# A change to a kernel

A Trainium2 kernel in Tile. Each change is traced through the code before it is run; then its result is given, and at the end why.

## The inputs

From the reference program:

~~~python
D_MODEL = 2048
BATCH = 1
SEQ = 256
DEPTH = 1
HY_WIDTH = D_MODEL // 2
ATT_WIDTH = D_MODEL - HY_WIDTH
HY_ORDER = 2
HY_SHORT = 3
HY_EMB = 33
HY_BANDS = (HY_EMB - 1) // 2
HY_FFN = 64
HY_DIRS = 2
HY_TARGET = 1e-2
HY_FAST_DECAY = 0.3
HY_SLOW_DECAY = 1.5
HEAD_DIM = 128
N_HEADS = ATT_WIDTH // HEAD_DIM
N_KV_HEADS = 2
Q_PER_KV = N_HEADS // N_KV_HEADS
KV_WIDTH = N_KV_HEADS * HEAD_DIM
ROPE_THETA = 10000.0
ROPE_AXIS_DIM = HEAD_DIM // 2
GRID_W = 64
Q_BLOCK = 128
IN_WIDTH = (HY_ORDER + 1) * HY_WIDTH + ATT_WIDTH + 2 * KV_WIDTH
N_EXPERTS = 16
EXPERT_FF = 1536
CAPACITY_FACTOR = 2
NORM_EPS = 1e-6
DN_ALPHA = (2 * DEPTH) ** 0.25
DN_BETA = (8 * DEPTH) ** -0.25
kernel_name = "hymba_hyena_gqa_axial_ec_moe_deepnorm"
~~~

The reference program's inputs, by name, type and shape:

~~~text
x: float32 [1, 256, 2048]
w_in: float32 [2048, 4608]
b_in: float32 [4608]
hy_conv_w: float32 [3, 3072]
hy_conv_b: float32 [3072]
hy_ffn_w1: float32 [33, 64]
hy_ffn_b1: float32 [64]
hy_sin_f1: float32 [64]
hy_ffn_w2: float32 [64, 64]
hy_ffn_b2: float32 [64]
hy_sin_f2: float32 [64]
hy_ffn_w3: float32 [64, 4096]
hy_decay: float32 [2, 2, 1024]
hy_skip: float32 [2, 1024]
q_norm: float32 [128]
k_norm: float32 [128]
g_hy: float32 [1024]
g_attn: float32 [1024]
w_out: float32 [2048, 2048]
ln1_g: float32 [2048]
ln1_b: float32 [2048]
w_router: float32 [2048, 16]
b_router: float32 [16]
w_gate: float32 [16, 2048, 1536]
w_up: float32 [16, 2048, 1536]
w_down: float32 [16, 1536, 2048]
ln2_g: float32 [2048]
ln2_b: float32 [2048]
~~~

## The kernel

This version passes the check below. Parts that the changes do not touch are left out, as marked.

~~~python
import itertools
import math
from contextlib import ExitStack
import numpy as np
import concourse.bass as bass
import concourse.tile as tile
from concourse import mybir
F32 = mybir.dt.float32
FR = mybir.dt.float32r
AF = mybir.ActivationFunctionType
ALU = mybir.AluOpType
AX = mybir.AxisListType
D = 2048
L = 256
KD = D // 128
HW = 1024
NCT = HW // 128
NH = 8
E = 16
FF = 1536
CAP = 32
EPS = 1e-6
ALPHA = 2.0 ** 0.25
SLOT = 3072
OUT_CHUNKS = [(0, 384), (384, 384), (768, 384), (1152, 384), (1536, 256), (1792, 256)]
# ... lines 26 to 37 stand in the diff
    i = np.arange(128)
    tau = i + 0.5
    k = np.stack([i, 255 - i])
    th = 2.0 * math.pi * (k + 0.5) / 512.0
    ang = tau[:, None, None] * th[None]
# ... lines 43 to 48 left out
    f4 = np.float32
    inv = f4(1.0) / (f4(10000.0) ** (np.arange(0, 64, 2, dtype=f4) / f4(64)))
    tok = np.arange(L)
    rang = np.concatenate([(tok // 64).astype(f4)[:, None] * inv, (tok % 64).astype(f4)[:, None] * inv], 1)
    rc, rs = np.cos(rang), np.sin(rang)
    rc2 = np.concatenate([rc, rc], 1).reshape(2, 128, 128).transpose(1, 0, 2)
    rs2 = np.concatenate([-rs, rs], 1).reshape(2, 128, 128).transpose(1, 0, 2)
    t = np.linspace(0.0, 1.0, L, dtype=f4)
    nt = -t[l]
    mix = [cf, sf, fc, fs, ic, si, nt, rc2, rs2]
    mix = np.concatenate([m.reshape(128, -1).astype(f4) for m in mix], 1)
    w = f4(2.0 * math.pi) * np.arange(L, dtype=f4)[:, None] / f4(L)
    f = np.linspace(1e-4, 15, 16, dtype=f4)[None]
    emb = np.concatenate([t[:, None], np.cos(f * w), -np.sin(f * w)], 1).astype(f4)
    embt = emb[l.T.reshape(-1)].T
    sel = np.zeros((128, 16), f4)
# ... lines 65 to 71 stand in the diff
    n = {k: np.asarray(v) for k, v in i.items()}
    x = n["x"].reshape(L, D)
    o = {}
    o["mixc"], embt, o["base"] = constants()
    o["xt"] = c(x.T.reshape(KD, 128, L).transpose(1, 0, 2))
    o["xr"] = c(x.reshape(2, 128, D).transpose(1, 0, 2))
    dei = np.concatenate([np.arange(0, 128, 2), np.arange(1, 128, 2)])
    cols = []
    qo, ko, vo = 3 * HW, 3 * HW + 1024, 3 * HW + 1280
    cols += [ko + dei, ko + 128 + dei, vo + np.arange(128), vo + 128 + np.arange(128)]
    cols += [qo + h * 128 + dei for h in range(NH)]
    qkv = np.concatenate(cols)
    hy = np.concatenate([j * HW + ct * 128 + np.arange(128) for ct in range(NCT) for j in range(3)])
    perm = np.concatenate([hy, qkv])
    w = n["w_in"][:, perm].reshape(2, 8, 128, 12, 384)
    o["win"] = c(w.transpose(3, 0, 2, 1, 4).reshape(12, 2, 128, SLOT))
    o["bqkv"] = c(n["b_in"][qkv].reshape(1, 1536))
    hp = np.zeros((128, NCT, 18), np.float32)
    for j in range(3):
        s = slice(j * HW, (j + 1) * HW)
        hp[:, :, 5 * j] = n["b_in"][s].reshape(NCT, 128).T
        for m in range(3):
            hp[:, :, 5 * j + 1 + m] = n["hy_conv_w"][m, s].reshape(NCT, 128).T
        hp[:, :, 5 * j + 4] = n["hy_conv_b"][s].reshape(NCT, 128).T
    for m in range(2):
# ... lines 97 to 104 stand in the diff
    nrm = []
    for g in (n["q_norm"], n["k_norm"]):
        nrm += [g[0::2], g[1::2], g[1::2], g[0::2]]
    o["nrm"] = c(np.concatenate(nrm).reshape(1, 512))
    ffn = np.concatenate([n["hy_ffn_w2"], n["hy_ffn_b1"][:, None], n["hy_sin_f1"][:, None],
                          n["hy_ffn_b2"][:, None], n["hy_sin_f2"][:, None]], 1)
    o["ffn"] = c(np.concatenate([ffn, ffn], 0))
    o["emb"] = c(np.concatenate([embt, n["hy_ffn_w1"]], 1))
    w3 = n["hy_ffn_w3"].reshape(64, 4, NCT, 128).transpose(2, 0, 1, 3).reshape(NCT, 64, 512)
    o["w3"] = c(np.concatenate([w3, w3], 1))
    o["dec"] = c(n["hy_decay"].reshape(4, NCT, 128).transpose(1, 0, 2).reshape(NCT, 1, 512))
    wo = n["w_out"].reshape(2, 8, 128, D)
    o["wo"] = c(np.concatenate([wo[:, :, :, a:a + b].transpose(0, 2, 1, 3).reshape(2, 128, 8 * b)
# ... lines 118 to 120 left out
    o["w_down"] = c(n["w_down"].reshape(E, 12, 128, 8, 256).transpose(0, 3, 2, 1, 4).reshape(E, 8, 128, SLOT))
    o["rows"] = c(np.stack([n["ln1_g"], n["ln1_b"], n["ln2_g"], n["ln2_b"]]).reshape(1, 4 * D))
    return o
ORDER = ["mixc", "base", "xt", "xr", "win", "bqkv", "par", "nrm", "ffn", "emb", "w3", "dec", "wo",
         "w_gate", "w_up", "w_down", "rows"]
def body(tc, a, out, upto=None):
    nc = tc.nc
    V, S, G, T, Q = nc.vector, nc.scalar, nc.gpsimd, nc.tensor, nc.sync
    main = ExitStack()
    def bcast(ap, n, off=0):
        return bass.AP(tensor=ap.tensor, offset=ap.offset + off, ap=[[0, 128], [1, n]])
    per = main.enter_context(tc.tile_pool(name="per", bufs=1, side="left"))
    ring_a = main.enter_context(tc.tile_pool(name="ra", bufs=RA, side="left"))
# ... lines 134 to 141 stand in the diff
    def slot(dt=F32):
        p = rings[state["n"] % len(rings)]
        state["n"] += 1
        return p.tile([128, SLOT], dt, name="w", tag="w")
    def bank(shape, tag="m"):
# ... lines 147 to 165 stand in the diff
    G.memset(nb, 1.0)
    def rsqrt(o, v, shape):
        G.tensor_tensor(o, v, mh[:, 0:1].to_broadcast(shape) if len(shape) == 2 else
                        mh[:, None, 0:1].to_broadcast(shape), op=ALU.pow)
    warm = wk.tile([128, 512], F32, name="warm", tag="dc", bufs=1)
    G.memset(warm, 0.0)
    pw = bank([128, 512])
# ... lines 173 to 179 stand in the diff
    xh = big(FR).rearrange("p (k t) -> p k t", t=L)
    xl = big(FR).rearrange("p (k t) -> p k t", t=L)
    wt = {}
    def load_win(i):
        wt[i] = []
        for h in range(2):
            t = slot()
            Q.dma_start(t, a["win"][i, h])
            wt[i].append(t)
    def xload(k, n, tag, bufs):
        s = wk.tile([128, 256 * n], F32, name="xs", tag=tag, bufs=bufs)
        Q.dma_start(s, a["xt"][:, k:k + n, :].rearrange("p k t -> p (k t)"))
# ... lines 192 to 207 left out
    Q.dma_start(emb, a["emb"])
    Q.dma_start(ffn, a["ffn"])
# ... lines 210 to 212 left out
    w0.append(slot())
    wpart(1, 0, 2)
    xload(12, 4, "pm", 1)
    wpart(1, 2, 2)
    wt[0] = w0
    Q.dma_start(par, a["par"])
# ... lines 219 to 234 stand in the diff
        for cst in PI2:
            V.scalar_tensor_tensor(t, r, -cst, t, op0=ALU.mult, op1=ALU.add)
        V.tensor_scalar(t, t, 3.1415925, -3.1415925, op0=ALU.min, op1=ALU.max)
        S.activation(dst, t, AF.Sin)
    def filter_mlp():
        p1 = bank([128, 128])
# ... lines 241 to 255 stand in the diff
    def rope_tables():
        rcs = wk.tile([128, 2, 2, 128], F32, name="rcs", tag="t2", bufs=1)
        Q.dma_start(rcs.rearrange("p z a b -> p (z a b)"), a["mixc"][:, 1538:2050])
        nrm = wk.tile([128, 512], F32, name="nrm", tag="w3", bufs=2)
        Q.dma_start(nrm, bcast(a["nrm"], 512))
        for m in range(2):
# ... lines 262 to 271 stand in the diff
    rsq = pa.tile([128, 2, NH], F32, name="rsq")
    nrsq = pa.tile([128, 2, NH], F32, name="nrsq")
    qts = {}
    def units(srcs, n, per_unit, mm):
        todo = [(t, u) for t in srcs for u in range(per_unit)]
# ... lines 277 to 287 left out
    def qkv_proj(i, box):
        ts = wt.pop(NCT + i)
        ps = [bank([128, 512], f"ip{t}") for t in range(2)]
        box.extend(ps)
        def mm(kp, h, l):
            for kk in range(2):
                k = 2 * kp + kk
                c = slice(kk * 384, (kk + 1) * 384)
                for t in range(2):
                    ts_ = slice(t * 128, (t + 1) * 128)
                    o = ps[t][:, :384]
                    T.matmul(o, xh[:, k, ts_], h[:, c], start=k == 0, stop=False)
                    T.matmul(o, xl[:, k, ts_], h[:, c], start=False, stop=False)
# ... lines 301 to 309 stand in the diff
                V.tensor_tensor(vt[:, t, i, :], ps[t][:, vs], bq[:, vs], op=ALU.add)
# ... lines 311 to 322 stand in the diff
        heads = [0, 1] if i == 0 else [0, 1] if i == 1 else [2, 3, 4] if i == 2 else [5, 6, 7]
        if m == 0:
            hs = slice(heads[0], heads[0] + n)
            V.tensor_scalar(rsq[:, :, hs], r[:, :, :n], 128.0 ** -0.5, None, op0=ALU.mult)
# ... lines 327 to 334 stand in the diff
            for z in range(2):
                V.tensor_tensor(tb[:, :n, z * 64:(z + 1) * 64], raw[:, t, :n, (1 - z) * 64:(2 - z) * 64],
                                tabs[:, m, 1, t, None, z * 64:(z + 1) * 64].to_broadcast([128, n, 64]),
                                op=ALU.mult)
            V.tensor_tensor(ta[:, :n], ta[:, :n], tb[:, :n], op=ALU.add)
# ... lines 340 to 346 stand in the diff
            for t in range(2):
                T.transpose(pt[:, t * 128:(t + 1) * 128], rot[t][:, j, :], ident)
# ... lines 349 to 355 stand in the diff
        yield
        live = []
        while gens or live:
            if gens:
                live.append(gens.pop(0))
            for g in list(live):
                if next(g, None) is None:
                    live.remove(g)
            yield
    def attend(h):
        kv = h // 4
        qT = qts.pop(h)
# ... lines 368 to 377 stand in the diff
        V.reciprocal(st[:, :, 3], st[:, :, 2])
        for t in range(2):
            V.tensor_scalar(p[:, t, :], p[:, t, :], st[:, t, 3:4], None, op0=ALU.mult)
        yield True
        pt = bank([128, 2, L])
# ... lines 383 to 406 stand in the diff
        w3 = wk.tile([128, 512], F32, name="w3", bufs=2)
        Q.dma_start(w3, a["w3"][ct])
# ... lines 409 to 419 stand in the diff
            V.tensor_tensor(hw, hw, ph[z], op=ALU.mult)
            if z == 0:
                G.memset(hw[0:1, 256:512], 0.0)
# ... lines 423 to 429 stand in the diff
                T.matmul(pe[:, p_, :], tb_[:, p_, :], pm[:, z, p_, :], start=True, stop=True)
            ev = wk.tile([128, 2, 128], F32, name="ev", bufs=1)
            S.activation(ev.rearrange("p a b -> p (a b)"), pe[:, 0, :], AF.Copy)
            od = pe[:, 1, :].rearrange("p (a b) -> p a b", a=2)
            V.tensor_tensor(gt[:, :, z, 0, :], od, ev, op=ALU.add)
            if z == 0:
                V.tensor_tensor(gt[:, :, z, 1, :], ev, od, op=ALU.subtract)
            else:
                V.tensor_tensor(gt[:, :, z, 1, :], od, ev, op=ALU.subtract)
        done.add(ct)
    def conv(u, cti, o, dcol, y):
        cs = wk.tile([128, 2, 128], F32, name="cs", bufs=2)
        V.tensor_tensor(cs[:, 0, :], u[:, 128:256], u[:, 127::-1], op=ALU.add)
        V.tensor_tensor(cs[:, 1, :], u[:, 128:256], u[:, 127::-1], op=ALU.subtract)
        yield
        pt = bank([128, 2, 128])
        for z in range(2):
            T.transpose(pt[:, z, :], cs[:, z, :], ident)
        ct = wk.tile([128, 2, 128], F32, name="cst", bufs=2)
# ... lines 449 to 487 left out
    def hy_mix(ct, os_):
        us = []
        for j in range(3):
            pd = wk.tile([128, L + 2], F32, name="pd", bufs=2)
            G.memset(pd[:, 0:L + 2:L + 1], 0.0)
            cc = lambda m: hp[:, ct, 5 * j + m:5 * j + m + 1]
            S.activation(pd[:, 1:L + 1], os_[j], AF.Identity, bias=cc(0))
            u = wk.tile([128, L], F32, name=f"u{j}", bufs=2)
            S.activation(u, pd[:, 1:L + 1], AF.Identity, bias=cc(4), scale=cc(2))
            V.scalar_tensor_tensor(u, pd[:, 0:L], cc(1), u, op0=ALU.mult, op1=ALU.add)
            V.scalar_tensor_tensor(u, pd[:, 2:L + 2], cc(3), u, op0=ALU.mult, op1=ALU.add)
            us.append(u)
        y = wk.tile([128, L], F32, name="y", bufs=1)
        yield from conv(us[0], ct, 0, hp[:, ct, 15:16], y)
        V.tensor_tensor(us[1], us[1], y, op=ALU.mult)
        y = wk.tile([128, L], F32, name="y", bufs=1)
# ... lines 504 to 511 stand in the diff
        else:
            sq = wk.tile([128, L], F32, name="sqy", bufs=1)
            G.tensor_tensor(sq, y, y, op=ALU.mult)
            G.tensor_tensor(sqh, sqh, sq, op=ALU.add)
        if ct == NCT - 1:
            token_rms(sqh, 0)
    def token_rms(sq, z):
        pr = bank([128, 2])
        for t in range(2):
# ... lines 521 to 526 stand in the diff
        for g in list(side):
            if next(g, True):
                side.remove(g)
    def first_filters():
        yield
        yield from filter_mlp()
        yield from filters(0)
    for i in range(NCT + 4):
        if i == 1:
            Q.dma_start(wt[1][1], a["win"][1, 1])
        elif i:
            load_win(i)
        if i == NCT - 1:
            rope_tables()
        if i < NCT:
            side.append(first_filters() if i == 0 else filters(i))
        box = []
        for _ in hy_proj(i, box) if i < NCT else qkv_proj(i - NCT, box):
            tick()
# ... lines 546 to 570 stand in the diff
        pc = bank([128, 2, E])
        T.matmul(pc.rearrange("p z e -> p (z e)"), ones.to_broadcast([128, 128]), gs.rearrange("p z e -> p (z e)"),
                 start=True, stop=True)
        V.tensor_copy(rb[:, 0, :], pc[:, 0, :])
        V.tensor_tensor(rb[:, 1, :], pc[:, 1, :], br, op=ALU.add)
    bs = per.tile([128, 2, 8, 6], F32, name="bs")
    pls = []
    def out_proj(half, c0, cn, ps):
        t_ = slot()
# ... lines 580 to 601 stand in the diff
                V.tensor_copy(rt, pt)
            yield
# ... lines 604 to 616 stand in the diff
        for t in range(2):
            T.matmul(pls[1][:, t, :], lt[:, t * 128:(t + 1) * 128], sel, start=t == 0, stop=False,
                     skip_group_check=True)
    for half in (0, 1):
        for ci, (c0, cn) in enumerate(OUT_CHUNKS):
            if half == 1 and ci == 0:
                while side:
# ... lines 624 to 635 stand in the diff
            if half == 1:
                while side:
                    tick()
                side.append(route_chunk(c0, cn) if ci < len(OUT_CHUNKS) - 2 else itertools.chain(
                    route_chunk(c0, cn), route_fold() if ci < len(OUT_CHUNKS) - 1 else ()))
                for q in range(c0 // 256, (c0 + cn) // 256):
                    for t in range(2):
                        V.bn_stats(bs[:, t, q, :], res[:, t, q * 256:(q + 1) * 256])
    while side:
        tick()
# ... lines 646 to 671 stand in the diff
    S.activation(aff, aff, AF.Exp)
    V.tensor_reduce(sm[:, :, 1], aff, axis=AX.X, op=ALU.add)
    V.reciprocal(sm[:, :, 2], sm[:, :, 1])
    V.tensor_tensor(aff, aff, sm[:, :, 2:3].to_broadcast([128, 2, E]), op=ALU.mult)
    for q in range(4):
        for t in range(2):
# ... lines 678 to 694 stand in the diff
    src = pf
    for i in range(4):
        V.max(m8[:, 8 * i:8 * i + 8], src)
        if i < 3:
            V.match_replace(at, m8[:, 8 * i:8 * i + 8], src, -1.0)
            src = at
    V.tensor_scalar(gtm, pf, m8[:, 31:32], None, op0=ALU.is_gt, op1=ALU.add, accum_out=nq)
    V.tensor_scalar(eqm, pf, m8[:, 31:32], None, op0=ALU.is_equal)
    V.tensor_tensor_scan(cg, gtm, gtm, 0.0, op0=ALU.add, op1=ALU.bypass)
# ... lines 704 to 710 stand in the diff
        T.matmul(psl[:, t, :], cg[:, ts_], ident[:E, :E], start=True, stop=False)
        T.matmul(psl[:, t, :], ce[:, ts_], ident[:E, :E], start=False, stop=True)
# ... lines 713 to 719 stand in the diff
    onehot(0, psl)
    V.tensor_copy(slt, psl)
    xgs = {}
    gb = None
    n_exp = E if upto is None else int(upto)
    def gather(g, k):
# ... lines 726 to 732 stand in the diff
            T.matmul(pt, xn[:, t, k * 128:(k + 1) * 128],
                     ohs[g][:, t].rearrange("p e c -> p (e c)"), start=t == 0, stop=t == 1)
        if k % 2:
# ... lines 736 to 751 stand in the diff
    accs = []
# ... lines 753 to 759 stand in the diff
            for t in range(2):
                V.tensor_tensor(acc[:, t, cs], xn[:, t, cs], p, op=ALU.mult)
# ... lines 762 to 779 stand in the diff
                    T.matmul(p[32 * j:32 * j + 32, :384], xg[:, k, c0:c0 + CAP],
# ... lines 781 to 796 stand in the diff
        g4 = pm_.tile([128, 2, 4, CAP], F32, name="g4", bufs=1)
        pt = bank([128, L])
        for t in range(2):
            V.tensor_scalar(g4[:, t], ohs[e // EG][:, t, e % EG, None, :].to_broadcast([128, 4, CAP]), aff[:, t, e:e + 1], None,
                            op0=ALU.mult)
            T.transpose(pt[:, t * 128:(t + 1) * 128], g4[:, t].rearrange("p q c -> p (q c)"), ident)
        sc = pm_.tile([128, L], F32, name="sc", bufs=2)
        S.activation(sc, pt, AF.Copy)
        if e == 0:
            init_acc()
# ... lines 807 to 813 stand in the diff
        for n in range(8):
            w = slot()
            pieces = [(0, 128), (128, 256)] if last and n == 7 else [(0, 256)]
            for a0, a1 in pieces:
                c3 = lambda v: v.rearrange("p (b c) -> p b c", c=256)[:, :, a0:a1]
                if len(pieces) > 1:
                    Q.dma_start(c3(w), c3(a["w_down"][e, n]))
                else:
                    Q.dma_start(w, a["w_down"][e, n])
                py = bank([128, L])[:, :a1 - a0]
                for c in range(3):
                    for j in range(4):
                        T.matmul(py[32 * j:32 * j + 32, :], hT[:, c, 32 * j:32 * j + 32], c3(w)[:, 3 * j + c, :],
# ... lines 827 to 829 left out
                po = bank([128, 2, L])[:, :, :a1 - a0]
# ... lines 831 to 834 left out
                if last:
                    for t in range(2):
                        V.bn_stats(bs2[:, t, n + (a0 > 0), :], acc[:, t, ds_])
                    if a1 < 256 or n < 7:
                        V.tensor_tensor(acc[:, :, ds_], acc[:, :, ds_], gb[:, None, ds_].to_broadcast([128, 2, a1 - a0]),
                                        op=ALU.mult)
            if e % EG == EG - 1 and e + 1 < E:
                for k in (2 * n, 2 * n + 1):
                    gather(e // EG + 1, k)
    for e in range(n_exp):
        if e == n_exp - 1:
            room = big().rearrange("p (z d) -> p z d", d=D)
# ... lines 847 to 878 stand in the diff
    for t in range(2):
# ... lines 880 to 886 stand in the diff
def _close(*st):
    for s in st:
        s.close()
def kernel(**inputs):
# ... lines 891 to 904 left out
~~~

## The check

Each version is built for the chip and then run in the instruction-level simulator with its race detector on. The run must end, and the outputs must be finite and agree with the reference within bounds. A version can fail by a data race, a semaphore race, a deadlock, NaN or inf, wrong values, a read of memory that it has not written, or a refusal by the build. The simulator fills memory that was never written with NaN and refuses most reads of bytes that still belong to an earlier tile. Tile gives a tile its slot at its first write; tiles of one tag take their slots in the order in which the code first writes them, while other ready work may be reordered; a deadlock over slots is found when the kernel is built.

## Change 1, to the kernel above

~~~diff
--- before.py
+++ after.py
@@ -26,12 +26,24 @@
 EG = 2
 MAGIC = 12582912.0
 KL = OUT_CHUNKS[-1][0] // 128
-RA, RB, RC_ = 3, 6, 3
+RA = 3
+RB = 4
+RD = 4
+RC_ = 2
 NSPLIT = 4
 AHEAD = 2
+XCI = 3
+XH = 0
+PRE = (0, 1, 2)
+AHD = (0,)
 FSTEP = 3
+F0 = 0
+F1 = 1
+F2 = 1
 EXTRA = 4
-HOT1, HOT2, HOT3 = 4, 6, 4
+Y2 = 2
+HOT1 = 4
+HOT2 = 14
 WARM = 3
 PI2 = [6.28125, 0.0019350051879882812, 3.0199159819e-07]
 def constants():
@@ -65,7 +77,7 @@
     for g in range(4):
         sel[32 * g + np.arange(16), np.arange(16)] = 1.0
     base = np.concatenate([np.eye(128, dtype=f4), sel, np.tile(np.arange(1, 33, dtype=f4), (128, 1)),
-                           np.ones((128, 1), f4)], 1)
+                           np.ones((128, 1), f4), np.full((128, 1), ALPHA, f4)], 1)
     return np.ascontiguousarray(mix), np.ascontiguousarray(embt), np.ascontiguousarray(base)
 def layout(i):
     c = np.ascontiguousarray
@@ -97,8 +109,7 @@
         hp[:, :, 15 + m] = n["hy_skip"][m].reshape(NCT, 128).T
     hp[:, :, 17] = n["g_hy"].reshape(NCT, 128).T
     ln = lambda v: v.reshape(KD, 128).T
-    wr = np.zeros((128, KD, 32), np.float32)
-    wr[:, :, :E] = n["w_router"].reshape(KD, 128, E).transpose(1, 0, 2)
+    wr = n["w_router"].reshape(KD, 128, E).transpose(1, 0, 2)
     o["par"] = c(np.concatenate([ln(n["ln1_g"]), ln(n["ln1_b"]), wr.reshape(128, -1),
                                  np.broadcast_to(n["b_router"], (128, E)), n["g_attn"].reshape(NH, 128).T,
                                  hp.reshape(128, -1)], 1))
@@ -134,8 +145,9 @@
     s1b = ExitStack()
     pb = s1b.enter_context(tc.tile_pool(name="pb", bufs=1, side="left"))
     s1a = ExitStack()
-    pa = s1a.enter_context(tc.tile_pool(name="pa", bufs=1, side="right"))
-    wk = s1a.enter_context(tc.tile_pool(name="wk", bufs=2, side="right"))
+    pa = s1a.enter_context(tc.tile_pool(name="pa", bufs=1, side="left"))
+    s1h = ExitStack()
+    wk = s1h.enter_context(tc.tile_pool(name="wk", bufs=2, side="right"))
     psum = main.enter_context(tc.tile_pool(name="psum", bufs=2, space=bass.MemoryType.PSUM))
     rings = [ring_a]
     state = {"n": 0}
@@ -147,19 +159,18 @@
         return psum.tile(shape, F32, name=tag, tag=tag, bufs=4 if tag == "m" else 2)
     def big(dt=F32):
         return per.tile([128, 4096], dt, name="big", tag="big", bufs=2)
-    def dump(t, cols):
-        Q.dma_start(out.rearrange("b s d -> (b s) d")[:t.shape[0], :cols], t)
-    base = per.tile([128, 177], F32, name="base")
-    par = per.tile([128, 712], F32, name="par")
+    base = per.tile([128, 178], F32, name="base")
+    par = per.tile([128, 456], F32, name="par")
     ident = base[:, 0:128]
     sel = base[:, 128:144]
     iota = base[:, 144:176]
     ones = base[:, 176:177]
+    alpha = base[:, 177:178]
     g1, b1 = par[:, 0:16], par[:, 16:32]
-    wr = par[:, 32:544].rearrange("p (k e) -> p k e", e=32)
-    br = par[:, 544:560]
-    g_att = par[:, 560:568]
-    hp = par[:, 568:712].rearrange("p (c n) -> p c n", n=18)
+    wr = par[:, 32:288].rearrange("p (k e) -> p k e", e=E)
+    br = par[:, 288:304]
+    g_att = par[:, 304:312]
+    hp = par[:, 312:456].rearrange("p (c n) -> p c n", n=18)
     mh = per.tile([128, 8], F32, name="mh")
     V.memset(mh, -0.5)
     nb = per.tile([128, 2, 2], F32, name="nb")
@@ -173,7 +184,7 @@
     for _ in range(WARM):
         T.matmul(pw, warm[:, :128], warm, start=True, stop=True)
     emb = wk.tile([33, 320], F32, name="emb", tag="w3", bufs=2)
-    ffn = pa.tile([128, 68], F32, name="ffn")
+    ffn = wk.tile([128, 68], F32, name="ffn", bufs=1)
     pre = wk.tile([128, 8], F32, name="pre", tag="y", bufs=1)
     V.memset(pre, 0.0)
     S.activation(pre, pre, AF.Sin)
@@ -219,16 +230,16 @@
     w1 = [slot(), slot()]
     Q.dma_start(w1[0], a["win"][1, 0])
     Q.dma_start(base, a["base"])
-    mixc = pa.tile([128, 1538], F32, name="mixc")
+    mixc = wk.tile([128, 1538], F32, name="mixc", bufs=1)
     Q.dma_start(mixc, a["mixc"][:, 0:1538])
     wt[1] = w1
     tab = lambda n: mixc[:, n * 256:(n + 1) * 256].rearrange("p (a b) -> p a b", a=2)
     CF, SF, FC, FS, IC, IS = [tab(n) for n in range(6)]
     NT = mixc[:, 1536:1538]
-    h2 = pa.tile([128, 128], F32, name="h2")
-    def sine(dst, ps, b, f):
-        t = wk.tile([128, 128], F32, name="sa", tag="hw", bufs=2)
-        r = wk.tile([128, 128], F32, name="sb", tag="hw", bufs=2)
+    h2 = wk.tile([128, 2, 128], FR, name="h2", bufs=1)
+    def sine(dst, ps, b, f, n):
+        t = wk.tile([128, n], F32, name="sa", tag="hw", bufs=2)
+        r = wk.tile([128, n], F32, name="sb", tag="hw", bufs=2)
         V.tensor_scalar(t, ps, b, f, op0=ALU.add, op1=ALU.mult)
         V.tensor_scalar(r, t, 1.0 / (2.0 * math.pi), MAGIC, op0=ALU.mult, op1=ALU.add)
         V.tensor_scalar(r, r, -MAGIC, None, op0=ALU.add)
@@ -241,15 +252,20 @@
         for z in range(2):
             T.matmul(p1[64 * z:64 * z + 64, :], emb[:, 256:320], emb[:, 128 * z:128 * z + 128], start=True, stop=True)
         h1 = wk.tile([128, 128], F32, name="h1", tag="dc", bufs=1)
-        sine(h1, p1, ffn[:, 64:65], ffn[:, 65:66])
-        yield
-        yield
-        yield
-        p2 = bank([128, 128])
+        sine(h1, p1, ffn[:, 64:65], ffn[:, 65:66], 128)
+        yield
+        yield
+        yield
+        p2 = bank([128, 2, 128])
         for z in range(2):
             zs = slice(64 * z, 64 * z + 64)
-            T.matmul(p2[zs, :], ffn[zs, 0:64], h1[zs, :], start=True, stop=True)
-        sine(h2, p2, ffn[:, 66:67], ffn[:, 67:68])
+            for q in range(2):
+                T.matmul(p2[64 * q:64 * q + 64, z, :], ffn[zs, 0:64], h1[zs, :], start=True, stop=True)
+        hf = wk.tile([128, 256], F32, name="hf", tag="sqy", bufs=1)
+        sine(hf, p2.rearrange("p z l -> p (z l)"), ffn[:, 66:67], ffn[:, 67:68], 256)
+        hr = h2.rearrange("p z l -> p (z l)")
+        S.activation(hr, hf, AF.Copy)
+        V.tensor_tensor(hr[64:128], hf[64:128], hr[64:128].bitcast(F32), op=ALU.subtract)
         yield
         yield
     tabs = pa.tile([128, 2, 2, 2, 128], F32, name="tabs")
@@ -262,10 +278,10 @@
             for z, tb_ in enumerate((rcs[:, 0], rcs[:, 1])):
                 gsl = nrm[:, (2 * m + z) * 128:(2 * m + z + 1) * 128]
                 G.tensor_tensor(tabs[:, m, z], tb_, gsl[:, None, :].to_broadcast([128, 2, 128]), op=ALU.mult)
-    mxh = pb.tile([128, KD, L], FR, name="mxh")
-    mxl = pb.tile([128, KD, L], FR, name="mxl")
-    sqa = pb.tile([128, L], F32, name="sqa")
-    sqh = pb.tile([128, L], F32, name="sqh")
+    mxh = [p.tile([128, KD // 2, L], FR, name="mxh") for p in (pa, pb)]
+    mxl = [p.tile([128, KD // 2, L], FR, name="mxl") for p in (pa, pb)]
+    sqa = pa.tile([128, L], F32, name="sqa")
+    sqh = pa.tile([128, L], F32, name="sqh")
     rr = per.tile([128, 2, 2], F32, name="rr")
     kT = pa.tile([128, 2, L], F32, name="kT")
     vt = pa.tile([128, 2, 2, 128], F32, name="vt")
@@ -301,9 +317,9 @@
                     T.matmul(o, xh[:, k, ts_], l[:, c], start=False, stop=k == KD - 1)
         yield from units(ts, 768, 4, mm)
     def qkv_post(i, ps):
-        bq = wk.tile([128, 384], F32, name="bq", bufs=1)
+        bq = pa.tile([128, 384], F32, name="bq", bufs=1)
         Q.dma_start(bq, bcast(a["bqkv"], 384, i * 384))
-        raw = wk.tile([128, 2, 3, 128], F32, name="raw", bufs=1)
+        raw = pa.tile([128, 2, 3, 128], F32, name="raw", bufs=1)
         for t in range(2):
             if i < 2:
                 vs = slice(256, 384) if i == 0 else slice(0, 128)
@@ -311,12 +327,12 @@
             qs = slice(0, 256) if i == 0 else slice(128, 384) if i == 1 else slice(0, 384)
             n = (qs.stop - qs.start) // 128
             V.tensor_tensor(raw[:, t, :n].rearrange("p h d -> p (h d)"), ps[t][:, qs], bq[:, qs], op=ALU.add)
-        ss = wk.tile([128, 2, 3], F32, name="ss", bufs=2)
+        ss = pa.tile([128, 2, 3], F32, name="ss", bufs=2)
         for t in range(2):
             for j in range(n):
-                jk = wk.tile([128, 128], F32, name="jk", tag="sqy", bufs=1)
+                jk = pa.tile([128, 128], F32, name="jk", bufs=1)
                 S.activation(jk, raw[:, t, j], AF.Square, accum_out=ss[:, t, j:j + 1])
-        r = wk.tile([128, 2, 3], F32, name="r", bufs=2)
+        r = pa.tile([128, 2, 3], F32, name="r", bufs=2)
         V.tensor_scalar(ss[:, :, :n], ss[:, :, :n], 1.0 / 128.0, EPS, op0=ALU.mult, op1=ALU.add)
         rsqrt(r[:, :, :n], ss[:, :, :n], [128, 2, n])
         m = 1 if i == 0 else 0
@@ -327,8 +343,8 @@
             V.tensor_scalar(nrsq[:, :, hs], r[:, :, :n], -(128.0 ** -0.5), None, op0=ALU.mult)
         rot = [None, None]
         for t in range(2):
-            ta = wk.tile([128, 3, 128], F32, name="ta", bufs=2)
-            tb = wk.tile([128, 3, 128], F32, name="tb", bufs=1)
+            ta = pa.tile([128, 3, 128], F32, name="ta", bufs=2)
+            tb = pa.tile([128, 3, 128], F32, name="tb", bufs=1)
             rot[t] = ta
             G.tensor_tensor(ta[:, :n], raw[:, t, :n], tabs[:, m, 0, t, None, :].to_broadcast([128, n, 128]),
                             op=ALU.mult)
@@ -340,7 +356,8 @@
             if m == 1:
                 for j in range(2):
                     V.tensor_scalar(ta[:, j], ta[:, j], r[:, t, j:j + 1], None, op0=ALU.mult)
-        yield
+        for _ in range(Y2):
+            yield
         gens = []
         for j in range(n):
             pt = bank([128, L])
@@ -349,7 +366,7 @@
             if m == 1:
                 dst = kT[:, j, :]
             else:
-                dst = wk.tile([128, L], F32, name="qT", bufs=3)
+                dst = pa.tile([128, L], F32, name="qT", bufs=3)
                 qts[heads[j]] = dst
                 gens.append(attend(heads[j]))
             S.activation(dst, pt, AF.Copy)
@@ -368,10 +385,10 @@
         ps = bank([128, 2, L])
         for t in range(2):
             T.matmul(ps[:, t, :], qT[:, t * 128:(t + 1) * 128], kT[:, kv, :], start=True, stop=True)
-        st = wk.tile([128, 2, 4], F32, name="st", bufs=2)
+        st = pa.tile([128, 2, 4], F32, name="st", bufs=2)
         V.tensor_reduce(st[:, :, 0], ps, axis=AX.X, op=ALU.max)
         V.tensor_tensor(st[:, :, 1], st[:, :, 0], nrsq[:, :, h], op=ALU.mult)
-        p = wk.tile([128, 2, L], F32, name="p", bufs=2)
+        p = pa.tile([128, 2, L], F32, name="p", bufs=2)
         for t in range(2):
             S.activation(p[:, t, :], ps[:, t, :], AF.Exp, bias=st[:, t, 1:2], scale=rsq[:, t, h:h + 1],
                          accum_out=st[:, t, 2:3])
@@ -383,24 +400,23 @@
         for kb in range(2):
             for t in range(2):
                 T.transpose(pt[:, kb, t * 128:(t + 1) * 128], p[:, t, kb * 128:(kb + 1) * 128], ident)
-        pT = wk.tile([128, 2, L], F32, name="pT", bufs=1)
+        pT = pa.tile([128, 2, L], F32, name="pT", bufs=1)
         S.activation(pT, pt, AF.Copy)
         yield True
         po = bank([128, L])
         for kb in range(2):
             T.matmul(po, vt[:, kb, kv, :], pT[:, kb, :], start=kb == 0, stop=kb == 1)
-        S.activation(mxh[:, 8 + h, :], po, AF.Copy, scale=g_att[:, h:h + 1])
-        V.scalar_tensor_tensor(mxl[:, 8 + h, :], po, g_att[:, h:h + 1], mxh[:, 8 + h, :].bitcast(F32),
+        S.activation(mxh[1][:, h, :], po, AF.Copy, scale=g_att[:, h:h + 1])
+        V.scalar_tensor_tensor(mxl[1][:, h, :], po, g_att[:, h:h + 1], mxh[1][:, h, :].bitcast(F32),
                                op0=ALU.mult, op1=ALU.subtract)
         if h == 0:
             S.activation(sqa, po, AF.Square)
         else:
-            sq = wk.tile([128, L], F32, name="sq", bufs=1)
+            sq = pa.tile([128, L], F32, name="sq", bufs=1)
             S.activation(sq, po, AF.Square)
             G.tensor_tensor(sqa, sqa, sq, op=ALU.add)
     def filters(ct):
-        if ct:
-            yield
+        for _ in range(F0 if ct else 0):
             yield
         gt = wk.tile([128, 2, 2, 2, 128], F32, name="gt", bufs=2)
         gts[ct] = gt
@@ -409,11 +425,19 @@
         dc = wk.tile([128, 512], F32, name="dc", bufs=1)
         Q.dma_start(dc, bcast(a["dec"], 512, ct * 512))
         S.activation(dc, dc, AF.Abs)
+        wh = wk.tile([128, 512], FR, name="wh", tag="hw", bufs=2)
+        wl = wk.tile([128, 512], FR, name="wl", tag="hw", bufs=2)
+        for _ in range(F1 if ct else 0):
+            yield
+        S.activation(wh, w3, AF.Copy)
+        G.tensor_tensor(wl, w3, wh.bitcast(F32), op=ALU.subtract)
+        for _ in range(F2 if ct else 1):
+            yield
         pm = wk.tile([128, 2, 2, L], F32, name="pm", bufs=1)
         ph = [bank([128, 512]) for _ in range(2)]
         for z in range(2):
-            zs = slice(64 * z, 64 * z + 64)
-            T.matmul(ph[z], h2[zs, :], w3[zs, :], start=True, stop=True)
+            T.matmul(ph[z], h2[:, z, :], wh, start=True, stop=False)
+            T.matmul(ph[z], h2[:, z, :], wl, start=False, stop=True)
         for z in range(2):
             hw = wk.tile([128, 512], F32, name="hw", bufs=2)
             S.activation(hw, dc, AF.Exp, scale=NT[:, z:z + 1])
@@ -423,7 +447,7 @@
             G.tensor_tensor(pm[:, 0, z], hw[:, 0:256], hw[:, 256:512], op=ALU.add)
             G.tensor_tensor(pm[:, 1, z], hw[:, 0:256], hw[:, 256:512], op=ALU.subtract)
         for z, tb_ in enumerate((FC, FS)):
-            for _ in range(FSTEP if z == 0 else 1):
+            for _ in range(FSTEP if z == 0 and ct else 1):
                 yield
             pe = bank([128, 2, L])
             for p_ in range(2):
@@ -504,8 +528,8 @@
         yield from conv(us[1], ct, 1, hp[:, ct, 16:17], y)
         V.tensor_tensor(us[2], us[2], y, op=ALU.mult)
         y = us[2]
-        S.activation(mxh[:, ct, :], y, AF.Copy, scale=hp[:, ct, 17:18])
-        V.scalar_tensor_tensor(mxl[:, ct, :], y, hp[:, ct, 17:18], mxh[:, ct, :].bitcast(F32),
+        S.activation(mxh[0][:, ct, :], y, AF.Copy, scale=hp[:, ct, 17:18])
+        V.scalar_tensor_tensor(mxl[0][:, ct, :], y, hp[:, ct, 17:18], mxh[0][:, ct, :].bitcast(F32),
                                op0=ALU.mult, op1=ALU.subtract)
         if ct == 0:
             G.tensor_tensor(sqh, y, y, op=ALU.mult)
@@ -521,6 +545,11 @@
             T.matmul(pr[:, t:t + 1], sq[:, t * 128:(t + 1) * 128], ones, start=True, stop=True)
         V.tensor_scalar(rr[:, z], pr, 1.0 / HW, EPS, op0=ALU.mult, op1=ALU.add)
         rsqrt(rr[:, z], rr[:, z], [128, 2])
+    pre = {}
+    def ahead(pool):
+        i = len(pre)
+        w = pre["w_gate", i] = pool.tile([128, SLOT], F32, name="w", tag="w")
+        Q.dma_start(w, a["w_gate"][0, i])
     gts, done = {}, set()
     side = []
     def tick():
@@ -546,25 +575,21 @@
         while len(side) > (1 if i == 0 else 0) and i < NCT + 3:
             tick()
         side.append(hy_mix(i, box) if i < NCT else qkv_post(i - NCT, box))
-    if upto == "mix":
-        while side:
-            tick()
-        token_rms(sqa, 1)
-        s1a.close()
-        for z in range(2):
-            Q.dma_start(out.rearrange("b s d -> (b s) d")[128 * z:128 * z + 128, :],
-                        mxh.rearrange("p a b -> p (a b)")[:, z * 2048:(z + 1) * 2048].bitcast(F32))
-        return _close(s1b, main)
+        if i == NCT:
+            s1h.close()
+            ring_b = main.enter_context(tc.tile_pool(name="rb", bufs=RB, side="right"))
+        elif i > NCT and i - NCT - 1 in PRE:
+            ahead(ring_b)
     res = big().rearrange("p (t d) -> p t d", t=2)
     Q.dma_start(res, a["xr"])
     for t in range(2):
         S.activation(res[:, t, :], res[:, t, :], AF.Copy, scale=ALPHA)
-    gb_ = pb.tile([128, KD, E], F32, name="gb_", tag="rt", bufs=2)
-    V.tensor_tensor(gb_, wr[:, :, :E], b1[:, :, None].to_broadcast([128, KD, E]), op=ALU.mult)
+    gb_ = pa.tile([128, KD, E], F32, name="gb_", tag="raw", bufs=1)
+    V.tensor_tensor(gb_, wr, b1[:, :, None].to_broadcast([128, KD, E]), op=ALU.mult)
     gw = wr
-    V.tensor_tensor(gw, wr, g1[:, :, None].to_broadcast([128, KD, 32]), op=ALU.mult)
+    V.tensor_tensor(gw, wr, g1[:, :, None].to_broadcast([128, KD, E]), op=ALU.mult)
     gs = pb.tile([128, 2, E], F32, name="gs")
-    V.tensor_reduce(gs[:, 0, :], gw[:, :, :E].rearrange("p k e -> p e k"), axis=AX.X, op=ALU.add)
+    V.tensor_reduce(gs[:, 0, :], gw.rearrange("p k e -> p e k"), axis=AX.X, op=ALU.add)
     V.tensor_reduce(gs[:, 1, :], gb_.rearrange("p k e -> p e k"), axis=AX.X, op=ALU.add)
     rb = per.tile([128, 2, E], F32, name="rb")
     def router_consts():
@@ -580,22 +605,22 @@
         Q.dma_start(t_[:, :8 * cn], a["wo"][half, :, 8 * c0:8 * (c0 + cn)])
         def mm(kp, h, l):
             for kk in range(2):
-                k = 8 * half + 2 * kp + kk
+                k = 2 * kp + kk
                 c = slice(kk * cn, (kk + 1) * cn)
                 first, last = kp + kk == 0, kp == 3 and kk == 1
                 for t in range(2):
                     ts_ = slice(t * 128, (t + 1) * 128)
                     o = ps[t][:, :cn]
-                    T.matmul(o, mxh[:, k, ts_], h[:, c], start=first, stop=False)
-                    T.matmul(o, mxl[:, k, ts_], h[:, c], start=False, stop=False)
-                    T.matmul(o, mxh[:, k, ts_], l[:, c], start=False, stop=last)
+                    T.matmul(o, mxh[half][:, k, ts_], h[:, c], start=first, stop=False)
+                    T.matmul(o, mxl[half][:, k, ts_], h[:, c], start=False, stop=False)
+                    T.matmul(o, mxh[half][:, k, ts_], l[:, c], start=False, stop=last)
         yield from units([t_], 2 * cn, 4, mm)
     def route_chunk(c0, cn):
         for k in range(c0 // 128, (c0 + cn) // 128):
             pt = bank([128, L])
             for t in range(2):
                 T.transpose(pt[:, t * 128:(t + 1) * 128], res[:, t, k * 128:(k + 1) * 128], ident)
-            rt = pb.tile([128, L], F32, name="rt", bufs=2)
+            rt = spare[:, k % 3]
             if k % 2 or k >= KL:
                 S.activation(rt, pt, AF.Copy)
             else:
@@ -604,13 +629,13 @@
             if k == 0:
                 pls.append(bank([128, L]))
             if k < KL:
-                T.matmul(pls[0][32 * (k % 4):32 * (k % 4) + 32, :], gw[:, k, :], rt, start=k < 4, stop=k >= KL - 4)
+                T.matmul(pls[0][32 * (k % 4):32 * (k % 4) + 32, :], par[:, 32 + E * k:64 + E * k], rt, start=k < 4, stop=k >= KL - 4)
                 continue
             for t in range(2):
-                T.matmul(pls[1][:, t, :], rt[:, t * 128:(t + 1) * 128], gw[:, k, :E], start=False, stop=k == KD - 1,
+                T.matmul(pls[1][:, t, :], rt[:, t * 128:(t + 1) * 128], gw[:, k, :], start=False, stop=k == KD - 1,
                          skip_group_check=True)
     def route_fold():
-        lt = pb.tile([128, L], F32, name="lt", tag="rt", bufs=2)
+        lt = spare[:, 3]
         S.activation(lt, pls[0], AF.Copy)
         yield
         pls.append(bank([128, 2, E]))
@@ -624,12 +649,19 @@
                     tick()
                 token_rms(sqa, 1)
                 s1a.close()
-                ring_b = main.enter_context(tc.tile_pool(name="rb", bufs=RB, side="right"))
+                ring_d = main.enter_context(tc.tile_pool(name="rd", bufs=RD, side="right"))
             ps = [bank([128, 512], f"ip{t}") for t in range(2)]
             for _ in out_proj(half, c0, cn, ps):
                 tick()
             if half == 0 and ci == 1:
                 router_consts()
+            if half == 0 and ci in AHD:
+                ahead(ring_b)
+            if half == XH and ci == XCI:
+                room = big()
+                spare = room[:, SLOT:].rearrange("p (n t) -> p n t", t=L)
+                extra = pre["w_up", EXTRA] = room[:, :SLOT]
+                Q.dma_start(extra, a["w_up"][0, EXTRA])
             for t in range(2):
                 rs_ = res[:, t, c0:c0 + cn]
                 V.scalar_tensor_tensor(rs_, ps[t][:, :cn], rr[:, half, t:t + 1], rs_, op0=ALU.mult, op1=ALU.add)
@@ -646,26 +678,28 @@
     s1b.close()
     pm_ = main.enter_context(tc.tile_pool(name="pm", bufs=1, side="left"))
     ring_c = main.enter_context(tc.tile_pool(name="rc", bufs=RC_, side="left"))
-    rings[:] = [ring_b] * RB + [ring_c] * RC_ + [ring_a] * RA
-    state["n"] = 0
-    extra = big()[:, :SLOT]
-    Q.dma_start(extra, a["w_up"][0, EXTRA])
-    def moments(bs):
-        mv = per.tile([128, 5, 2], F32, name="mv", bufs=2)
+    rings[:] = [ring_b] * RB + [ring_d] * RD + [ring_a] * RA + [ring_c] * RC_
+    state["n"] = len(pre) - 1
+    def moments(bs, pre=None):
+        mv = per.tile([128, 6, 2], F32, name="mv", bufs=2)
         for t in range(2):
             V.bn_aggr(mv[:, 0:2, t], bs[:, t])
         V.tensor_scalar(mv[:, 2], mv[:, 1], EPS, None, op0=ALU.add)
         G.tensor_tensor(mv[:, 3], mv[:, 2], mh[:, 0:2], op=ALU.pow)
+        if pre:
+            pre(mv)
         V.scalar_tensor_tensor(mv[:, 4], mv[:, 0], -1.0, mv[:, 3], op0=ALU.mult, op1=ALU.mult)
         return mv
     pg = pls[1]
     xn = res
     aff = per.tile([128, 2, E], F32, name="aff")
-    mv = moments(bs)
+    def center(mv):
+        V.tensor_scalar(mv[:, 5], mv[:, 0], -1.0, None, op0=ALU.mult)
+        for t in range(2):
+            V.scalar_tensor_tensor(aff[:, t], rb[:, 0], mv[:, 5, t:t + 1], pg[:, t], op0=ALU.mult, op1=ALU.add)
+    mv = moments(bs, center)
     for t in range(2):
-        V.scalar_tensor_tensor(aff[:, t], rb[:, 0], mv[:, 4, t:t + 1], rb[:, 1], op0=ALU.mult, op1=ALU.add)
-    for t in range(2):
-        V.scalar_tensor_tensor(aff[:, t], pg[:, t], mv[:, 3, t:t + 1], aff[:, t], op0=ALU.mult, op1=ALU.add)
+        V.scalar_tensor_tensor(aff[:, t], aff[:, t], mv[:, 3, t:t + 1], rb[:, 1], op0=ALU.mult, op1=ALU.add)
     sm = per.tile([128, 2, 3], F32, name="sm")
     V.tensor_reduce(sm[:, :, 0], aff, axis=AX.X, op=ALU.max)
     V.tensor_tensor(aff, aff, sm[:, :, 0:1].to_broadcast([128, 2, E]), op=ALU.subtract)
@@ -678,17 +712,17 @@
             cs = slice(q * 512, (q + 1) * 512)
             S.activation(xn[:, t, cs], res[:, t, cs], AF.Identity, bias=mv[:, 4, t:t + 1], scale=mv[:, 3, t:t + 1])
     hot = bank([128, 512], "ip0")
-    def warm_up(n):
+    def warm_up(n, src):
         for _ in range(n):
-            T.matmul(hot, ident, par[:, :512], start=True, stop=True)
-    warm_up(HOT1)
+            T.matmul(hot[:, :256], ident, src, start=True, stop=True)
+    warm_up(HOT1, spare[:, (KD - 1) % 3])
     pf = bank([E, L])
     for t in range(2):
         T.transpose(pf[:, t * 128:(t + 1) * 128], aff[:, t, :], ident)
-    at = pm_.tile([E, L], F32, name="at", tag="h", bufs=2)
-    gtm = pm_.tile([E, L], F32, name="gtm", tag="h", bufs=2)
-    eqm = pm_.tile([E, L], F32, name="eqm", tag="hT", bufs=2)
-    cg = pm_.tile([E, L], F32, name="cg", tag="hT", bufs=2)
+    at = pm_.tile([E, L], F32, name="at", tag="h")
+    gtm = pm_.tile([E, L], F32, name="gtm", tag="g4")
+    eqm = pm_.tile([E, L], F32, name="eqm", tag="hT")
+    cg = pm_.tile([E, L], F32, name="cg", tag="xg")
     ce = pm_.tile([E, L], F32, name="ce", tag="sc", bufs=2)
     m8 = pm_.tile([E, 32], F32, name="m8")
     nq = pm_.tile([E, 1], F32, name="nq")
@@ -704,7 +738,7 @@
     V.tensor_tensor_scan(ce, eqm, eqm, nq[:, 0:1], op0=ALU.add, op1=ALU.bypass)
     G.tensor_tensor(cg, cg, gtm, op=ALU.mult)
     V.tensor_tensor(ce, ce, eqm, op=ALU.mult)
-    warm_up(HOT2)
+    warm_up(HOT2, par[:, :256])
     psl = bank([128, 2, E])
     for t in range(2):
         ts_ = slice(t * 128, (t + 1) * 128)
@@ -713,7 +747,7 @@
     slt = pm_.tile([128, 2, E], F32, name="slt")
     ohs = {}
     def onehot(g, src):
-        oh = ohs[g] = pm_.tile([128, 2, EG, CAP], F32, name="oh", bufs=3)
+        oh = ohs[g] = pm_.tile([128, 2, EG, CAP], F32, name="oh", bufs=2)
         for t in range(2):
             V.tensor_tensor(oh[:, t], iota[:, None, :].to_broadcast([128, EG, CAP]),
                             src[:, t, EG * g:EG * (g + 1), None].to_broadcast([128, EG, CAP]), op=ALU.is_equal)
@@ -726,7 +760,7 @@
         if k == 0:
             if g:
                 onehot(g, slt)
-            xgs[g] = pm_.tile([128, KD, EG * CAP], F32, name="xg", tag="xg", bufs=2)
+            xgs[g] = pm_.tile([128, KD, EG * CAP], F32, name="xg", tag="xg")
         xg = xgs[g]
         pt = bank([128, EG * CAP])
         for t in range(2):
@@ -736,16 +770,14 @@
             S.activation(xg[:, k, :], pt, AF.Identity, bias=b1[:, k:k + 1], scale=g1[:, k:k + 1])
         else:
             V.tensor_scalar(xg[:, k, :], pt, g1[:, k:k + 1], b1[:, k:k + 1], op0=ALU.mult, op1=ALU.add)
-    def row_tiles(r0, fill):
-        rows = pm_.tile([128, D // 2], F32, name="rows", tag="xg", bufs=2)
-        lead = pm_.tile([128, 128], F32, name="lead", bufs=1)
-        V.memset(lead, fill)
+    def row_tiles(r0):
+        rows = slot()
         for z in range(4):
-            G.dma_start(rows[32 * z:32 * z + 1, :], a["rows"][:, r0 * D + z * 1024:r0 * D + (z + 1) * 1024])
+            G.dma_start(rows[32 * z:32 * z + 1, :1024], a["rows"][:, r0 * D + z * 1024:r0 * D + (z + 1) * 1024])
         def chunk(z, q, tag="m"):
             p = bank([128, 512], tag)
             p0 = 64 * z + 32 * (q // 2)
-            T.matmul(p, lead[p0:p0 + 1, :], rows[p0:p0 + 1, q % 2 * 512:q % 2 * 512 + 512], start=True, stop=True,
+            T.matmul(p, alpha[p0:p0 + 1, :].to_broadcast([1, 128]), rows[p0:p0 + 1, q % 2 * 512:q % 2 * 512 + 512], start=True, stop=True,
                      tile_position=(p0, 0))
             return p
         return chunk
@@ -753,7 +785,7 @@
     def init_acc():
         acc = big().rearrange("p (t d) -> p t d", t=2)
         accs.append(acc)
-        chunk = row_tiles(0, ALPHA)
+        chunk = row_tiles(0)
         for q in range(4):
             cs = slice(q * 512, (q + 1) * 512)
             p = chunk(0, q)
@@ -762,18 +794,17 @@
             p = chunk(1, q)
             for t in range(2):
                 V.tensor_tensor(acc[:, t, cs], acc[:, t, cs], p, op=ALU.add)
-    def proj(e, nm, tag, pre=None):
+    def proj(e, nm, tag, step=None):
         xg = xgs[e // EG]
         c0 = (e % EG) * CAP
         p = bank([128, 512], tag)
         for s in range(8):
-            if e == 0 and nm == "w_up" and s == EXTRA:
-                w = extra
-            else:
+            w = pre.pop((nm, s), None)
+            if w is None:
                 w = slot()
                 Q.dma_start(w, a[nm][e, s])
-            if pre:
-                pre(s)
+            if step:
+                step(s)
             for kk in range(2):
                 k = 2 * s + kk
                 for j in range(4):
@@ -781,16 +812,16 @@
                              w[:, kk * FF + j * 384:kk * FF + (j + 1) * 384], start=k == 0, stop=k == KD - 1)
         return p[:, :384]
     def expert(e):
-        pre = None
+        step = None
         if e == 0:
             for k in range(2):
                 gather(0, k)
-            def pre(s):
+            def step(s):
                 for k in (2 * s + 2, 2 * s + 3):
                     if k < KD:
                         gather(0, k)
-        pg_ = proj(e, "w_gate", "ip0", pre)
-        h = pm_.tile([128, 384], F32, name="h", bufs=2)
+        pg_ = proj(e, "w_gate", "ip0", step)
+        h = pm_.tile([128, 384], F32, name="h")
         S.activation(h, pg_, AF.Silu)
         pu_ = proj(e, "w_up", "ip1")
         V.tensor_tensor(h, h, pu_, op=ALU.mult)
@@ -807,7 +838,7 @@
         pt = bank([128, 3, 128])
         for c in range(3):
             T.transpose(pt[:, c, :], h[:, c * 128:(c + 1) * 128], ident)
-        hT = pm_.tile([128, 3, 128], F32, name="hT", bufs=2)
+        hT = pm_.tile([128, 3, 128], F32, name="hT")
         S.activation(hT, pt, AF.Copy)
         acc = accs[0]
         last = e == n_exp - 1
@@ -847,32 +878,29 @@
             st, gb = room[:, 0], room[:, 1]
             rw = slot(FR)[:, :D]
             G.memset(st, 0.0)
-            for z in range(3):
-                Q.dma_start(st[32 * z:32 * z + 2, :], a["rows"].rearrange("o (r d) -> (o r) d", d=D)[2:4, :])
+            for p0, r0, rn in ((0, 2, 2), (2, 2, 1), (32, 2, 2)):
+                Q.dma_start(st[p0:p0 + rn, :], a["rows"].rearrange("o (r d) -> (o r) d", d=D)[r0:r0 + rn, :])
             S.activation(rw, st, AF.Copy)
             V.tensor_tensor(rw[32:34], st[32:34], rw[32:34].bitcast(F32), op=ALU.subtract)
-            pick = pm_.tile([2, 128], F32, name="pick")
-            V.tensor_copy(pick, ident[0:2, 0:1].to_broadcast([2, 128]))
             for q in range(4):
                 p = bank([128, 512])
-                T.matmul(p, pick, st[0:2, q * 512:(q + 1) * 512], start=True, stop=True)
+                T.matmul(p, ident[0:2, 0:1].to_broadcast([2, 128]), st[0:2, q * 512:(q + 1) * 512], start=True, stop=True)
                 S.activation(gb[:, q * 512:(q + 1) * 512], p, AF.Copy)
-            nb = pm_.tile([128, 2, 66], F32, name="nb")
+            nb = pm_.tile([128, 2, 34], F32, name="nb", tag="oh", bufs=2)
             V.memset(nb, 0.0)
             V.memset(nb[:, :, 1:34:32], 1.0)
             bs2 = pm_.tile([128, 2, 9, 6], F32, name="bs2")
         expert(e)
     acc = accs[0]
-    warm_up(HOT3)
     mv = moments(bs2)
     V.tensor_tensor(acc[:, :, D - 128:], acc[:, :, D - 128:], gb[:, None, D - 128:].to_broadcast([128, 2, 128]),
                     op=ALU.mult)
     nh = pm_.tile([128, 2], FR, name="nh")
     V.tensor_copy(nh, mv[:, 4])
     V.tensor_copy(nb[:, :, 0:33:32], nh.bitcast(F32)[:, :, None].to_broadcast([128, 2, 2]))
-    V.tensor_tensor(nb[:, :, 64], mv[:, 4], nh.bitcast(F32), op=ALU.subtract)
-    lead = pm_.tile([66, 2, 128], FR, name="lead2")
-    pt = bank([66, 2, 128], "ip1")
+    V.tensor_tensor(nb[:, :, 2], mv[:, 4], nh.bitcast(F32), op=ALU.subtract)
+    lead = pm_.tile([34, 2, 128], FR, name="lead2", tag="h")
+    pt = bank([34, 2, 128], "ip1")
     for t in range(2):
         T.transpose(pt[:, t, :], nb[:, t, :], ident)
     V.tensor_copy(lead, pt)
@@ -880,7 +908,7 @@
         for q in range(4):
             cs = slice(q * 512, (q + 1) * 512)
             p = bank([128, 512])
-            T.matmul(p, lead[:, t, :], rw[0:66, cs], start=True, stop=True)
+            T.matmul(p, lead[:, t, :], rw[0:34, cs], start=True, stop=True)
             V.scalar_tensor_tensor(acc[:, t, cs], acc[:, t, cs], mv[:, 3, t:t + 1], p, op0=ALU.mult, op1=ALU.add)
             Q.dma_start(out.rearrange("b (t p) d -> p (b t) d", p=128)[:, t, cs], acc[:, t, cs])
     main.close()
~~~

### Trace

1. The hunks in order.
- Constants: `RA=3, RB=4, RD=4, RC_=2`, `PRE`, `AHD`, `XCI=3`, `XH=0`, new yield counts.
- `base` gains an `alpha` column (178). `wr` is unpadded, so `par` is 456 wide.
- `pa` moves left; `wk` gets its own stack `s1h`. `ffn`, `mixc`, `h2` move to `wk`; `h2` becomes FR `[128,2,128]`.
- `filter_mlp`: `p2` is `[128,2,128]` with four matmuls; new `hf` (tag `sqy`); hi/lo split of `h2`.
- `mxh`/`mxl` split over `pa` and `pb`; `sqa`, `sqh` and the qkv and attention tiles go to `pa`.
- `filters`: `wh`, `wl` on tag `hw`; two FR matmuls per `ph[z]`.
- `pre` dictionary and `ahead`; `s1h.close()` at `i == NCT`; `ring_b` opens there.
- `gb_` goes on tag `raw`; `rt` and `lt` become `spare` slices; `ring_d`; `room` is taken in half 0.
- Ring order, `state["n"]`, `moments`/`center`, `warm_up(n, src)`.
- `pm_` tags lose buffers; `row_tiles` uses `slot()` and `alpha`; the final norm uses 34 rows.

2. `par` layout: 16+16+256+16+8+144 = 456, matching the slices. The router lhsT `par[:, 32+E*k:64+E*k]` is 32 columns wide and ends at 272 for k=13. Output rows 16..31 of each quadrant hold finite products, and `sel` is zero there. `warm_up(HOT2, par[:, :256])` is in range.

3. The `p2` matmuls. Before, `p2[zs, :]` took `ffn[zs]`, `h1[zs]`: row tile at partition 0 wrote PSUM partitions 0-63, and row tile 64 wrote partitions 64-127, so the quadrants were disjoint. Now the loop issues:
- z=0, q=0: operands on rows 0-63, output partitions 0-63, columns 0-127.
- z=0, q=1: rows 0-63, output partitions 64-127, columns 0-127.
- z=1, q=0: rows 64-127, output partitions 0-63, columns 128-255.
- z=1, q=1: rows 64-127, output partitions 64-127, columns 128-255.

`p2` is 256 fp32, 1 KiB per partition, one tile in one bank. Do two row tiles write the same bank and quadrants? The first and third matmuls both write quadrants 0-1; the second and fourth both write quadrants 2-3. In each pair the operands start at partition 0 and at 64. The Trainium skill, "TensorE: Matmul & The Clock Gate", states that the operand's start partition picks the row tile and that matmuls in distinct row groups run concurrently.

4. What orders them? The four are consecutive on TensorE with disjoint output bytes, so no data dependency links z=1 to z=0. Two TensorE instructions get queue order only. The Trainium skill, "PSUM — Partial Sum Buffer", states that writes from different row tiles of one tiling mode to one bank and quadrant collide and that software must synchronise them. No other instruction stands between these four. This is a PSUM bank conflict inherent in the issue sequence, met in `first_filters` at i=0. The `start=True` flags are harmless for values, since each group is a single matmul.

5. Values of the filter product. `ffn` is duplicated over both halves, so `hf` holds the same 64 features on partitions 0-63 and 64-127. `hr` gets hi everywhere, then lo on 64-127. `w3` is duplicated likewise, so the K=128 products with `wh` then `wl` give (hi+lo)·(wh+wl). Each `ph[z]` has its own bank and one group. The subtraction's two SBUF inputs both start at partition 64. `G.tensor_tensor(wl, …)` touches only SBUF.

6. Tag `hw`, two slots, for `filters(ct)`: `wh` and `wl` take both. All four `ph` matmuls precede `hw` in the code and depend only on `h2`, `wh`, `wl` and banks, so they free the slots for the two `hw` tiles. For ct=0, `filter_mlp` finishes its `sa`/`sb` pairs before `filters(0)` starts. `filters(1)` is appended after the loop drains `side` to one entry, and that survivor is `first_filters` or nothing, as `hy_mix(0)` is appended after the drain. The tick counts depend on `units`, whose lines are left out, so a possible interleaving is not settled. `hf` is freed long before the `sqy` tile at ct=1.

7. `s1h.close()` at i=8. The preceding `while len(side) > 0` drains `hy_mix(7)`. `qkv_post(0)` is only appended, and it uses `pa` and `tabs`. `rope_tables` ran at i=7. Whether `units` draws its split tiles from `wk` is in lines left out.

8. The name `pre`. The warm-up tile is read by `S.activation(pre, pre, AF.Sin)` before `pre = {}` rebinds it. `ahead` runs at i=9, 10, 11 and at half 0, ci 0, giving keys `w_gate` 0..3 and filling `ring_b`'s four slots. `w_up, 4` makes `len(pre)` 5, so `state["n"]` = 4, which points at the first `ring_d` entry. Each key pops once, at e=0. Gate slices 4..7 use `ring_d`.

9. Tag `big`, two slots: `xh`, `xl`, `res`, `room`, `acc`, final `room`. `res` and the first `room` follow the last projection. `acc` needs the first `room` freed: `extra` is read in `proj(0,"w_up")` and `spare` in `warm_up(HOT1)`, both before `init_acc`. The final `room` needs `res`, last read by `gather(7, ·)` in expert 13. `spare` is 1024 columns, four slices of 256. `spare[:, 15 % 3]` is slice 0, written at k=15.

10. `gb_` on tag `raw` is written while `qkv_post(3)` is still pending in `side`; its `raw` is written later in code and waits for `gb_`'s reduce, which needs only `par`. 256 columns fit in 384. No cycle forms. `mxh[1]` lives in `pb` and outlasts `s1a.close()`.

11. Single-buffer tags in `pm_`.
- `xg`: `cg` is last read by the `psl` matmuls before `gather(0,0)`; `gather(g+1)` follows expert 2g+1's projections.
- `h`: `at`, then each `h`, then `lead2`.
- `oh`, two slots: `ohs[1]` is made in expert 1, `ohs[2]` in expert 3 after `ohs[0]` is done; `nb` at e=15 takes the slot of `ohs[6]` while `ohs[7]` stays live.

12. Arithmetic. `center` gives pg − mean·rb0, then ×rstd + rb1, equal to the old form. Final rows of `st`: 0 g, 1 b, 2 g, 32 g, 33 b. With `nb` columns 0 = nh, 1 = 1, 2 = low part, 32 = nh, 33 = 1, the sum is nh·g_hi + b_hi + nl·g_hi + nh·g_lo + b_lo, as before. `rows` reads only `[:1024]` on partitions 0, 32, 64, 96, which the four DMAs write. Consecutive `chunk` matmuls from different row tiles use separate bank tiles.

13. Space. The totals need the left-out tiles of `units` and `conv`, so they cannot be formed. The MoE phase holds 13 ring slots, 156 KiB against 144 KiB before, plus 32 KiB of `big`, with `pm_` shrunk; a refusal is possible but not shown.

14. Weighing. The only fault shown by printed lines is step 4: row tiles 0 and 64 write one `p2` bank on shared quadrants with no ordering beyond the queue. Space refusal and tag interleaving remain unproven. The forecast is a PSUM bank conflict in `filter_mlp`, reported as a data race.

Verdict before the run: it fails with a data race (chance of passing: 24 in 100).

### Result

The version failed with a data race.

~~~text
PsumBankConflict: PSUM bank conflict (core 0): PE WRITE(m_275) and the earlier PE WRITE(m_275) both use PSUM bank 1, partitions 0-31, and nothing orders them: the earlier instruction is PE instruction #96 and engine PE is only synchronized with PE instructions through #41. PSUM collision: two Tensor Engine matmuls from different row tiles (stationary operands at SBUF partitions 0 and 64, tiling mode 64x64) write the same PSUM bank quadrant (partitions 0-63 and 0-63) without ordering. The PE array runs different row tiles of one tiling mode concurrently; on trn2 this is NRT error 1004 (PSUM_COLLISION) at 4 or more fp32 columns per matmul and silently wrong sums at 1-2 columns.
Prior Instruction I-276 :  PE Matmult wait:S[Activation_49]>=11 out=[dt.float32@m_275_set:[[256, 64], [1, 128]]] in=[dt.float32@h1_198_set:[[128, 64], [1, 128]], dt.float32@ffn_86_set:[[68, 64], [1, 64]]] start_tensor_calc=True stop_tensor_calc=True tile_size=(64, 64) tile_position=(0, 0) 
Current Instruction I-278 :  PE Matmult out=[dt.float32@m_275_set+128:[[256, 64], [1, 128]]] in=[dt.float32@h1_198_set+8192:[[128, 64], [1, 128]], dt.float32@ffn_86_set+4352:[[68, 64], [1, 64]]] start_tensor_calc=True stop_tensor_calc=True tile_size=(64, 64) tile_position=(64, 0) 
~~~

## Trying a fix

Step 3 found this fault: `m_275` is `p2`, I-276 is its z=0, q=0 matmul at row tile 0, and I-278 is z=1, q=0 at row tile 64, output offset 128. Each row tile needs its own bank; the wide `sine` can stay.

~~~diff
--- before.py
+++ after.py
@@ -241,5 +241,6 @@
         t = wk.tile([128, n], F32, name="sa", tag="hw", bufs=2)
         r = wk.tile([128, n], F32, name="sb", tag="hw", bufs=2)
-        V.tensor_scalar(t, ps, b, f, op0=ALU.add, op1=ALU.mult)
+        for c, pc in enumerate(ps):
+            V.tensor_scalar(t[:, 128 * c:128 * c + 128], pc, b, f, op0=ALU.add, op1=ALU.mult)
         V.tensor_scalar(r, t, 1.0 / (2.0 * math.pi), MAGIC, op0=ALU.mult, op1=ALU.add)
         V.tensor_scalar(r, r, -MAGIC, None, op0=ALU.add)
@@ -253,15 +254,15 @@
             T.matmul(p1[64 * z:64 * z + 64, :], emb[:, 256:320], emb[:, 128 * z:128 * z + 128], start=True, stop=True)
         h1 = wk.tile([128, 128], F32, name="h1", tag="dc", bufs=1)
-        sine(h1, p1, ffn[:, 64:65], ffn[:, 65:66], 128)
-        yield
-        yield
-        yield
-        p2 = bank([128, 2, 128])
+        sine(h1, [p1], ffn[:, 64:65], ffn[:, 65:66], 128)
+        yield
+        yield
+        yield
+        p2 = [bank([128, 128]) for _ in range(2)]
         for z in range(2):
             zs = slice(64 * z, 64 * z + 64)
             for q in range(2):
-                T.matmul(p2[64 * q:64 * q + 64, z, :], ffn[zs, 0:64], h1[zs, :], start=True, stop=True)
+                T.matmul(p2[z][64 * q:64 * q + 64, :], ffn[zs, 0:64], h1[zs, :], start=True, stop=True)
         hf = wk.tile([128, 256], F32, name="hf", tag="sqy", bufs=1)
-        sine(hf, p2.rearrange("p z l -> p (z l)"), ffn[:, 66:67], ffn[:, 67:68], 256)
+        sine(hf, p2, ffn[:, 66:67], ffn[:, 67:68], 256)
         hr = h2.rearrange("p z l -> p (z l)")
         S.activation(hr, hf, AF.Copy)
~~~

Two live tiles never share a bank, so row tiles 0 and 64 now write apart; within each bank both matmuls have one row tile and disjoint partitions. Tag `m` has four banks, and `p2` takes two until `sine` has read them. The two reads fill both halves of `t`, so values hold. Later phases were not reached: a space or slot fault would have shown at build, which leaves a hidden race or wrong value as the main risk. Chance of passing: 81 in 100.

The patched version passed the check.

The run confirms the cure, though not on a chip: each row tile now has its own `p2` tile, hence its own bank, and no later fault showed. No wait was added between the matmuls; the banks alone part them. A bank for each row tile is thus one cure and not, as the try's "needs" has it, the only one: a wait between the two row tiles' matmuls would also have ordered them. The patch gives up the single `p2` bank and one wide first read in `sine`, which becomes two 128-column reads; `hf` and the rest of the wide pass stay. No other printed place shows the slip.

## Why change 1 failed

The rule stands in the message and in the Trainium skill, "PSUM — Partial Sum Buffer", which agree: TensorE writes from different row tiles of one tiling mode into one bank and quadrant collide, and software must synchronise them. Before the change the two row tiles also shared one bank, but `p2[zs, :]` kept them in disjoint quadrants. With 128 fp32 columns per matmul, the message gives NRT error 1004 on trn2 (not run on a chip).

The trace in hindsight. Steps 3 and 4 decided it: they named the first and third `p2` matmuls, the pair that the message reports. One number is false: step 10 fits `gb_` into 384 columns, but `raw`, `[128, 2, 3, 128]`, has 768 per partition; the 256 columns fit all the same. Steps 6, 7 and 13 rested on left-out lines (`units`, `conv`) and left their doubts open. The failing version was built and ran, so the space refusal of step 13 and a slot deadlock on tag `hw` from step 6 did not occur. The patched version leaves `s1h.close()` untouched and passes, which settles step 7 for the check. The trace named no second fault, and the run showed none.

To carry over. When a change moves the output slices of matmuls whose operands start at different SBUF partitions, list bank and 32-partition quadrants per matmul. Two row tiles of one tiling mode that meet in one bank and quadrant can collide even on disjoint columns, unless a wait or an explicit drain orders them.
